# A change to a kernel

A Trainium2 kernel in Tile. Each change is traced through the code before it is run; then its result is given, and at the end why.

## The inputs

From the reference program:

~~~python
D_MODEL = 2048
BATCH = 1
SEQ = 512
DEPTH = 1
HEAD_DIM = 64
MIX_WIDTH = D_MODEL
N_HEADS_A = (MIX_WIDTH // 2) // HEAD_DIM
N_HEADS_B = (MIX_WIDTH // 2) // HEAD_DIM
WIDTH_A = N_HEADS_A * HEAD_DIM
WIDTH_B = N_HEADS_B * HEAD_DIM
IN_WIDTH = 4 * WIDTH_A + 4 * WIDTH_B
DILATED_CONFIGS = ((128, 1), (512, 4), (2048, 16))
NUM_BUCKETS = 32
T5_MAX_DISTANCE = 1024
GRID_W = 64
NA_ROWS = 8
NA_COLS = 16
NA_COL_BLOCKS = GRID_W // NA_COLS
NA_KEY_COLS = 2 * NA_COLS
DEEPNORM_ALPHA = (2.0 * DEPTH) ** 0.25
DEEPNORM_BETA = (8.0 * DEPTH) ** -0.25
LN_EPS = 1e-5
NEG_INF = -1e30
kernel_name = "hybrid_dilated_neighbourhood_encoder"
_drawn_inputs = setup_inputs
def setup_inputs(seed: int = 0) -> dict:
    key = jax.random.key(seed)
    ks = jax.random.split(key, 7)
    x = jax.random.normal(ks[0], (BATCH, SEQ, D_MODEL), jnp.float32)
    col_scale = np.ones((IN_WIDTH,), np.float32)
    col_scale[2 * WIDTH_A:3 * WIDTH_A] = DEEPNORM_BETA
    col_scale[4 * WIDTH_A + 2 * WIDTH_B:4 * WIDTH_A + 3 * WIDTH_B] = DEEPNORM_BETA
    w_in = (jax.random.normal(ks[1], (DEPTH, D_MODEL, IN_WIDTH), jnp.float32)
            * D_MODEL ** -0.5 * jnp.asarray(col_scale))
    w_out = jax.random.normal(ks[2], (DEPTH, MIX_WIDTH, D_MODEL), jnp.float32) * (MIX_WIDTH ** -0.5 * DEEPNORM_BETA)
    t5_bias = jax.random.normal(ks[3], (NUM_BUCKETS, N_HEADS_A), jnp.float32) * 0.5
    na_rpb = jax.random.normal(ks[4], (DEPTH, N_HEADS_B, 2 * NA_ROWS - 1, 2 * NA_COLS - 1), jnp.float32) * 0.5
    ln_gain = 1.0 + 0.05 * jax.random.normal(ks[5], (DEPTH, D_MODEL), jnp.float32)
    ln_bias = 0.02 * jax.random.normal(ks[6], (DEPTH, D_MODEL), jnp.float32)
    return {"x": x, "w_in": w_in, "w_out": w_out, "t5_bias": t5_bias,
            "na_rpb": na_rpb, "ln_gain": ln_gain, "ln_bias": ln_bias}
def setup_inputs(seed=0):
    import zlib
    import numpy as np
    out = dict(_drawn_inputs(seed))
    spreads = {}
    factors = {'t5_bias': 7.82, 'na_rpb': 6.29, 'ln_bias': 2.785}
    for name, (base, spread) in spreads.items():
        noise = np.random.default_rng([zlib.crc32(name.encode()), seed]).standard_normal(out[name].shape)
        drawn = base * np.exp(spread * noise) if base else spread * noise
        out[name] = __import__('jax').numpy.asarray(drawn.astype(out[name].dtype))
    for name, factor in factors.items():
        out[name] = (out[name] * factor).astype(out[name].dtype)
    return out
~~~

## The kernel

This version passes the check below. Parts that the changes do not touch are left out, as marked.

~~~python
import numpy as np
import concourse.bass as bass
import concourse.tile as tile
from concourse import mybir
F32 = mybir.dt.float32
F32R = mybir.dt.float32r
BF16 = mybir.dt.bfloat16
AF = mybir.ActivationFunctionType
ALU = mybir.AluOpType
D = 2048
S = 512
H = 16
KT = D // 128
PAIRS = 8
# ... lines 15 to 20 left out
ROW = 1024
WARM = 6
HALF = 256
# ... lines 24 to 30 left out
def _bucket_rows():
    delta = np.arange(-511, 512)
    n = np.abs(delta)
    mult = (n <= 64) * 1.0 + (n <= 256) * (n % 4 == 0) + (n % 16 == 0)
    rows = np.zeros((33, ROW), np.float32)
    rows[_buckets(delta), np.arange(1023)] = -1.0
# ... lines 37 to 48 left out
def _view(t, offset, dims):
    return bass.AP(tensor=t.tensor, offset=t.offset + offset, ap=dims)
BLOCKS = (("k", 0), ("q", 0), ("v", 0), ("k", 1), ("q", 1), ("v", 1))
ORDER = [(m % 2, m // 2) for m in range(2 * PAIRS)]
EARLY, MID = 4, 4
AWAKE = 9
BIAS = ((0, 24), (192, 32), (448, 24))
BW = 640
def hybrid_layer(tc, xT, xn, w_in, w_early, w_mid, w_gate, w_out, t5x, brow, rpb, cmask, eye, gain, lbias, out):
    nc = tc.nc
    from contextlib import ExitStack
    with ExitStack() as ctx:
        const = ctx.enter_context(tc.tile_pool(name="const", bufs=1))
        arena = ctx.enter_context(tc.tile_pool(name="arena", bufs=1))
        small = ctx.enter_context(tc.tile_pool(name="small", bufs=4))
        dram = ctx.enter_context(tc.tile_pool(name="dram", bufs=1, space=bass.MemoryType.DRAM))
        pacc = ctx.enter_context(tc.tile_pool(name="pacc", bufs=4, space=bass.MemoryType.PSUM))
        pss = ctx.enter_context(tc.tile_pool(name="pss", bufs=2, space=bass.MemoryType.PSUM))
        pst = ctx.enter_context(tc.tile_pool(name="pst", bufs=2, space=bass.MemoryType.PSUM))
        def f(ap):
            return ap.bitcast(F32)
        def split(raw, hi, lo):
            nc.scalar.activation(hi, raw, AF.Copy)
            nc.vector.tensor_tensor(lo, raw, f(hi), ALU.subtract)
        sizes = {"x": 1024, "s": 2048, "c": 1024, "n": 512, "r": 1024, "h": 1024, "t": 1024, "b": 1152, "u": 1024}
        def slot(tag, dtype=F32, name=None):
            return arena.tile([128, sizes[tag[0]]], dtype, name=name or tag, tag=tag)
        class Ring:
            def __init__(self, *tags):
                self.tags, self.n = tags, 0
            def next(self, name, dtype=F32):
                tag = self.tags[self.n % len(self.tags)]
                self.n += 1
                return slot(tag, dtype, name)
        def bank(pool, name):
            tag = {id(pacc): "acc", id(pss): "sc", id(pst): "pt"}[id(pool)]
            return pool.tile([128, 512], F32, name=name, tag=tag)
        halves = Ring(*(f"h{i}" for i in range(6)))
        ring_b = Ring("b0", "b1")
        def load_split(ring, src, width=1024):
            raw = ring.next("wraw")[:, :width]
# ... lines 90 to 95 left out
        idle = bank(pss, "sc")
        for _ in range(WARM):
# ... lines 98 to 106 left out
        y_d = dram.tile([PAIRS, 128, 2, S], F32, name="y_d")
        t_d = dram.tile([4, 4, 128, 1024], F32, name="t_d")
        rc_d = dram.tile([2 * PAIRS, 8, 128], F32, name="rc_d")
        v_d = [dram.tile([PAIRS, 128, 4, 256], F32, name=f"v{g}_d") for g in range(2)]
        def prep_a():
# ... lines 112 to 116 left out
            row = ring_b.next("bias")
            def rows():
# ... lines 119 to 132 left out
        def prep_b(g):
            held = []
            def rows():
# ... lines 136 to 160 left out
        X = [slot(f"x{k}", F32R, f"xk{k}").rearrange("p (s q) -> p s q", s=2) for k in range(KT)]
# ... lines 162 to 166 left out
        def operand(i, k):
            src, off = {1: (X, 0), 7: (X, HALF), 2: (X, 0), 4: (X, HALF), 5: (A5, 0), 6: (A6, 0), 3: (A3, 0)}[i]
# ... lines 169 to 213 left out
        def plain_block(src):
            ring = Ring("r8", "r9", "t4", "t5", "t6", "t7")
            sums = Ring("t0", "t1")
            accs = [bank(pacc, "acc") for _ in range(EARLY)]
            width = 128 * EARLY
            def mms(n, k, w, j, c=slice(0, S)):
                h, l = X[k][:, 0, c], X[k][:, 1, c]
                m = slice(128 * j, 128 * j + 128)
                acc = accs[j][:, c]
# ... lines 223 to 225 left out
            raws, last = [], []
            for i in range(8):
                xr = slot(f"r{i}", F32, "xraw")[:, :1024].rearrange("p (s q) -> p s q", s=2)
                raws.append(xr)
                for s in range(2):
                    k, n = i + 8 * s, 2 * i + s
                    if n == 0:
                        raw = ring.next("wraw")
# ... lines 234 to 284 left out
        def strassen_block(src, kind, g, hooks):
            base = len(jobs)
            units, tiles = (2, 1) if kind == "s" else (4, 2)
            def load(q, tags):
                def run():
                    for u in range(units):
                        raw = slot(tags[u], F32, "braw")
# ... lines 292 to 295 left out
            def product(i, pool, q, other=None, onto=None):
                accs = [] if onto is None else onto
                first, skip = onto is None, onto is not None
                def add(u):
                    if other is not None:
                        nc.vector.tensor_tensor(raws[q][u], raws[q][u], raws[other][u], ALU.add)
                def high(u):
                    h = halves.next("wh", F32R)
                    nc.scalar.activation(h, raws[q][u], AF.Copy)
                    return h
                def low(u, h):
                    l = halves.next("wl", F32R)
                    nc.vector.tensor_tensor(l, raws[q][u], f(h), ALU.subtract)
                    return h, l
                def run(u, h, l):
                    if u == 0 and first:
                        accs.extend(bank(pool, "acc") for _ in range(tiles))
                    if kind == "s":
                        for kk in range(4):
                            k = 4 * u + kk
                            ah, al = operand(i, k)
                            for n in range(2):
                                c = slice(256 * kk + 128 * n, 256 * kk + 128 * n + 128)
                                o = accs[0][:, HALF * n:HALF * n + HALF]
                                nc.tensor.matmul(o, h[:, c], ah, start=first and k == 0 and n == 0, stop=False, skip_group_check=skip)
                                nc.tensor.matmul(o, h[:, c], al, start=False, stop=False, skip_group_check=skip)
                                nc.tensor.matmul(o, l[:, c], ah, start=False, stop=k == 7 and n == 1, skip_group_check=skip)
                    for t in range(2 if kind != "s" else 0):
                        for kk in range(2):
                            k = 2 * u + kk
                            ah, al = operand(i, k)
                            c = slice(512 * kk, 512 * kk + 512)
                            q = slice(128 * t, 128 * t + 128)
                            nc.tensor.matmul(accs[t], ah[:, q], h[:, c], start=first and k == 0, stop=False, skip_group_check=skip)
                            nc.tensor.matmul(accs[t], al[:, q], h[:, c], start=False, stop=False, skip_group_check=skip)
                            nc.tensor.matmul(accs[t], ah[:, q], l[:, c], start=False, stop=k == 7, skip_group_check=skip)
                    if u == units - 1:
                        next(hooks, lambda: None)()
                jobs.extend((lambda u=u: add(u), lambda u=u: high(u), lambda h, u=u: low(u, h),
                             lambda h, l, u=u: run(u, h, l)) for u in range(units))
                return accs
            def at(product_, u, fn):
                behind.setdefault(base + units * product_ + u, []).append(fn)
# ... lines 339 to 346 left out
            p1 = product(1, pss, 0)
            p5 = product(5, pacc, 0, 1)
# ... lines 349 to 363 left out
            def combine_(t):
                r1, u3, w, c22 = (pair(n)[t] for n in ("r1", "u3", "w", "c22"))
# ... lines 366 to 368 left out
            def last(name, t):
                r1, w = pair("r1")[t], pair("w")[t]
# ... lines 371 to 377 left out
            home = {"c22": "c22", "c11": "u3", "c12": "r1", "c21": "w"}
# ... lines 379 to 384 left out
            def put(name, ch, half, t):
                o = p1[t] if name == "c11" else pair(home[name])[t]
                if kind == "v":
                    store_v(g, ch, half, t, o)
                    return
                sg = vst.next("sg")[:, :512]
                silu(sg, o)
                for n in range(2):
                    nc.sync.dma_start(sg_d[EARLY + 2 * ch + n][:, HALF * half:HALF * half + HALF], sg[:, HALF * n:HALF * n + HALF])
# ... lines 394 to 402 left out
        def run_blocks():
            ready = []
            for n in range(-4, len(jobs) + 8):
# ... lines 406 to 414 left out
                if 0 <= n < len(jobs):
                    jobs[n][3](*ready.pop(0))
        def sum_weights(n, u, kk):
            c, two = slice(512 * kk, 512 * kk + 512), []
            def load():
                two.extend(slot(f"b{m}", F32, "wsum")[:, :1024].rearrange("p (s q) -> p s q", s=2) for m in range(2))
                for m, q in enumerate((0, 8, 12, 4)):
                    nc.gpsimd.dma_start(two[m // 2][:, m % 2], w_out[q + u][:, c])
            def put(m):
                a, b = two
                o, p = ((a[:, 0], a[:, 1]), (a[:, 1], b[:, 0]), (b[:, 0], a[:, 0]), (b[:, 1], b[:, 0]))[m]
                nc.vector.tensor_tensor(o, o, p, ALU.add)
                nc.gpsimd.dma_start(t_d[m][u][:, c], o)
            behind.setdefault(n, []).append(load)
            for m in range(4):
                behind.setdefault(n + (5, 7, 8, 9)[m], []).append(lambda m=m: put(m))
        plain_block(w_early)
        tables = [lambda: None] * 4 + prep_b(0) + prep_b(1)
        hooks = {0: [lambda: None, prep_a()] + [lambda h=h: prep_heads(h) for h in range(0, 16, 4)], **dict(zip((1, 2, 3), (tables[:7], tables[7:14], tables[14:])))}
        for i, (kind, g) in enumerate(BLOCKS):
            strassen_block(w_in[16 * i:16 * i + 16], kind, g, iter(hooks.get(i, ())))
            if i == 0:
                for k in range(8):
                    behind.setdefault(4 + k, []).append(lambda k=k: split(late[k // 4][:, k % 4], A3[k][:, 0], A3[k][:, 1]))
            if i == 3:
                strassen_block(w_mid, "s", None, iter(()))
        for n, start in enumerate((93, 103, 113, 123, 133, 143, 153, 163)):
            sum_weights(start, n // 2, n % 2)
        with tc.manual_schedule(engines={mybir.EngineType.PE, mybir.EngineType.DVE, mybir.EngineType.Activation}):
            run_blocks()
        back = slot("s0", F32, "xback").rearrange("p (k q) -> p k q", k=8)
        for k in range(8):
            nc.sync.dma_start(back[:, k], xT[2 * k][:, HALF:])
            split(back[:, k], X[k][:, 0, HALF:], X[k][:, 1, HALF:])
        sg_out, sg_ring, rc_ring, y_ring = Ring("n6"), Ring("n8", "n9"), Ring("n10"), Ring("n5", "n7", "n11")
        stream = [w_gate[i] for i in range(2 * (2 * PAIRS - EARLY - MID))] + [w_out[8 * dc + u] for dc in (2, 3) for u in range(4)]
        left = [0] * len(stream)
        stream += [w_out[u] for u in range(4)]
        raw_ring, raws, ready, lows_due = Ring("r8", "r9", "c0", "c1"), [], [], []
        step, tasks = [-PROLOGUE], {}
        held = []
        def later(k, fn, dve=False):
            tasks.setdefault(step[0] + k, []).append((fn, dve))
        def prepare():
            while lows_due:
                low = lows_due.pop(0)
                low()
                held[:] = [h for h in held if h[1] is not low]
            while stream and len(raws) < 4:
                raws.append(raw_ring.next("wraw"))
                nc.sync.dma_start(raws[-1], stream.pop(0))
            if not left:
                return
            left.pop()
            raw = raws.pop(0)
            h, l = halves.next("wh", F32R), halves.next("wl", F32R)
            ready.append((h, l))
            later(1, lambda: nc.scalar.activation(h, raw, AF.Copy))
            def low():
                if not done:
                    nc.vector.tensor_tensor(l, raw, f(h), ALU.subtract)
                    done.append(True)
            done = []
            lows_due.append(low)
            later(1 if step[0] % 4 else 2, low, 1)
        def next_weight():
            prepare()
            return ready.pop(0)
        s_ring, p_ring = Ring("n0", "n1"), Ring("n2", "n3", "n4")
        orders = "p (h b q) -> p b h q", "p (b h q) -> p b h q"
        def gate_unit(j):
            acc = bank(pacc, "acc")
            for u in range(2):
                wh, wl = next_weight()
                for n, (w, s) in enumerate(((wh, 0), (wh, 1), (wl, 0))):
                    for k in range(8):
                        nc.tensor.matmul(acc, w[:, k * 128:k * 128 + 128], X[8 * u + k][:, s],
# ... lines 492 to 494 left out
            def second():
                nc.vector.scalar_tensor_tensor(sg, sg, 1.0, acc, op0=ALU.add, op1=ALU.mult)
                nc.gpsimd.dma_start(sg_d[j], sg)
            later(0, lambda: nc.scalar.activation(sg, acc, AF.Tanh, scale=0.5))
            later(1, second, 1)
        lows = []
        for i in range(2):
            ql = slot(f"t{4 * i + 3}", F32R, "ql").rearrange("p (a n) -> p a n", a=2)
            nc.gpsimd.memset(f(ql), 0.0)
            lows.append(ql)
        def load_kq(i):
            g, j = ORDER[i]
            t0 = 4 * (i % 2)
            kt = slot(f"t{t0}", F32R, "k").rearrange("p (a n) -> p a n", a=2)
            qt = slot(f"t{t0 + 1}", F32R, "q").rearrange("p (a n) -> p a n", a=2)
            ql = lows[i % 2]
            nc.sync.dma_start(f(kt.rearrange("p a n -> p (a n)")), k_d[g][j].rearrange("c s a q -> (c s) (a q)"))
            for a in range(2):
                nc.sync.dma_start(f(qt[:, a]), _view(q_d[g], (256 * j + 64 * a) * S, [[S, 64], [0, 2], [1, S]]))
            nc.sync.dma_start(f(ql[0:128:2]), q_d[g][j][1].rearrange("(a c) q -> c a q", a=2))
            loaded[i] = qt, ql, kt
        def load_v(i):
            g, j = ORDER[i]
            vv = slot(f"t{4 * (i % 2) + 2}", F32R, "vv").rearrange("p (b e) -> p b e", b=4)
            if g == 0:
                nc.sync.dma_start(f(vv.rearrange("p b e -> p (b e)")), v_d[g][j].rearrange("p b e -> p (b e)"))
            else:
                at = j * 128 * 1024
                for p0, c0, n, col, blk in ((0, 0, 4, 8, 0), (64, 0, 3, 0, 1), (64, 3, 1, 0, 0)):
                    nc.sync.dma_start(f(vv[p0:p0 + 64, c0:c0 + n].rearrange("p b e -> p (b e)")),
                                      _view(v_d[g], at + 1024 * col + 256 * blk,
# ... lines 526 to 530 left out
        def softmax(sc, bias, n, grp, i, col, to=0, p=None):
            s = s_ring.next("s")
            p = p_ring.next("p") if p is None else p
            mn = small.tile([128, 1], F32, name="mn", tag="mn")
            if col == 0:
                dens[i] = small.tile([128, 8], F32, name="den", tag="den")
            den = dens[i][:, col:col + 1]
            flat = (s[:, :n], sc[:, :n])
            if grp == 1:
                flat = (t.rearrange("p (r c) -> p r c", r=8) for t in flat)
            nc.vector.tensor_tensor_reduce(*flat, bias, 1.0, 3e38, ALU.add, ALU.min, mn)
# ... lines 542 to 551 left out
        two, outers = [slot(f"b{i}", F32, "biases") for i in range(2)], []
        for t in two:
            outers.append((t[:, 640:896], t[:, 896:1152]))
            nc.gpsimd.memset(t[:, 640:704], 0.0)
            nc.gpsimd.memset(t[:, 1088:1152], 0.0)
        def load_bias(h):
            g, _, _, hg = head(h)
# ... lines 559 to 562 left out
        def scores(n):
            h, b = divmod(n, 4)
            g, i, a, _ = head(h)
            qt, ql, kt = loaded[i]
            cols = slice(128 * b, 128 * b + 128)
            sc = bank(pss, "sc")
            o, ko = sc, kt[:, a]
            if g:
                rows = "p (r w) -> p r w"
                c0, w = COLS[b]
                o = sc[:, :8 * w].rearrange(rows, r=8)
                ko = ko.rearrange(rows, r=8)[:, :, c0:c0 + w]
            nc.tensor.matmul(o, qt[:, a, cols], ko, start=True, stop=False)
            nc.tensor.matmul(o, ql[:, a, cols], ko, start=False, stop=True)
            if g == 0:
                p, exponent = softmax(sc, biases[h][:, 48 - 16 * b:560 - 16 * b], 512, 0, i, 4 * a + b)
# ... lines 579 to 582 left out
            p, exponent = softmax(sc, biases[h][:, at:at + 8 * w].rearrange(rows, r=8), 8 * w, 1, i, 4 * a + b,
# ... lines 584 to 586 left out
        def turn(n):
            h, b = divmod(n, 4)
            p, nch = probs.pop(n)
            if b == 0:
                turned[h] = slot("s0", F32R, "th"), slot("s1", F32R, "tl")
            pt = bank(pst, "pt").rearrange("p (k q) -> p k q", k=4)
# ... lines 593 to 598 left out
            nc.scalar.activation(th, pt[:, :nch], AF.Copy)
# ... lines 600 to 602 left out
        def values(h):
            g, i, a, _ = head(h)
            vv = vs[i]
            pv = bank(pss, "pv")
            parts = near if g else full
            for m, src in enumerate(turned.pop(h)):
                for n, (kc, q0, q1, at) in enumerate(parts):
                    o, w = pv[:, q0:q1], src[:, at:at + q1 - q0]
                    if g and kc == 3:
                        o = pv.rearrange("p (b q) -> p b q", b=4)[:, 0::3]
                        w = src[:, 0:1024].rearrange("p (s q) -> p s q", s=8)[:, 0::7]
                    nc.tensor.matmul(o, vv[:, kc, a], w, start=m == 0 and n == 0, stop=m == 1 and n == 3)
            if a == 0:
                yt[i] = y_ring.next("y")
            me, other = slice(64 * a, 64 * a + 64), slice(64 - 64 * a, 128 - 64 * a)
            return pv[me], pv[other], yt[i][me], tmp[me]
# ... lines 619 to 628 stand in the diff
                rc = rc_ring.next("rc")
# ... lines 630 to 636 stand in the diff
        def gated(i):
            y = yt[i].rearrange("p (h q) -> p h q", h=2)
            def divide():
                nc.vector.tensor_tensor(yt[i], yt[i], rcs[i], ALU.mult)
                divided.add(i)
                later(0, high)
            def high():
                t = slot(y_tags[i], F32R, "yk").rearrange("p (h s q) -> p h s q", h=2, s=2)
                yk.append(t)
                nc.scalar.activation(t[:, :, 0], y, AF.Copy, scale=0.5)
                nc.gpsimd.dma_start(y_d[i % PAIRS][:, i // PAIRS], yt[i])
                hold(2, lambda: low(t))
            def low(t):
                nc.vector.scalar_tensor_tensor(t[:, :, 1], y, 0.5, f(t[:, :, 0]), op0=ALU.mult, op1=ALU.subtract)
                split_y.add(i)
            hold(2, divide)
        y_tags = [f"r{i}" for i in range(8)] + [f"x{i}" for i in range(6)] + ["x14", "x15"]
        yk, z, split_y, divided = [], [], set(), set()
        st = [small.tile([128, 4 + i // 3, 6], F32, name=f"st{i}", tag=f"st{i}", bufs=1) for i in range(4)]
        def out_mms(acc, t, u, wh, wl, first, last, part=slice(0, 512)):
            c = slice(t % 2 * 128, t % 2 * 128 + 128)
            for kk in range(2):
                k = 2 * u + kk
                assert k in split_y
                wk = slice(kk * 512 + part.start, kk * 512 + part.stop)
                for n, (s, w) in enumerate(((0, wh), (1, wh), (0, wl))):
                    nc.tensor.matmul(acc[:, part], yk[k][:, t // 2, s, c], w[:, wk], start=first and kk == 0 and n == 0,
                                     stop=last and kk == 1 and n == 2)
                    yield
        xl = {}
        def put(dc, t, acc, op=ALU.add):
            nc.vector.scalar_tensor_tensor(z[t][dc], xl[t, dc], ALPHA, acc, op0=ALU.mult, op1=op)
        def load_x(t):
            two = slot(f"x{7 + 2 * t}", F32, "xl").rearrange("p (d q) -> p d q", d=2)
            xl[t, 2], xl[t, 3] = two[:, 0], two[:, 1]
            nc.sync.dma_start(two.rearrange("p d q -> p (d q)"), xn[128 * t:128 * t + 128, 1024:2048])
        def out_first(dc):
            if dc == 2:
                for t in range(4):
                    two = slot(f"x{6 + 2 * t}", F32, f"z{t}").rearrange("p (s q) -> p s q", s=2)
                    z.append([None, None, two[:, 0], two[:, 1]])
            accs = []
            for u in range(4):
                wh, wl = next_weight()
                for t in range(4):
                    if u == 0:
                        accs.append(bank(pacc, "acc"))
                    yield from out_mms(accs[t], t, u, wh, wl, u == 0, u == 3)
                    if u == 3 and dc == 2:
                        later(0, lambda t=t: put(dc, t, accs[t]))
                    elif u == 3:
                        at(1 + t, lambda t=t: put(dc, t, accs[t]))
# ... lines 689 to 693 left out
        tmp, row = (lambda t: (t[:, :512], t[0:8, 512:640]))(slot("u0", F32, "tmp"))
        filler = fillers()
        def fill(n):
            for _ in range(n):
                next(filler, None)
        def hold(rank, fn):
            held.insert(sum(r <= rank for r, _ in held), (rank, fn))
        def behind_min(n):
            for _ in range(min(n, len(held))):
                held.pop(0)[1]()
        def close():
            for fn, dve in tasks.pop(step[0], ()):
                if dve and 0 <= step[0]:
                    hold(dve, fn)
                else:
                    fn()
            step[0] += 1
# ... lines 711 to 718 stand in the diff
            W[m] = slot(f"t{m % 4}", F32, "lraw") if m % 8 > 3 else raw_ring.next("lraw")
            nc.sync.dma_start(W[m], late_tiles[m])
        def factor(i, k):
            if i in (1, 2, 4):
                k += 8 if i != 1 else 0
                assert k in split_y
                o = yk[k][:, 1 if i == 4 else 0]
            else:
                assert (i, k) in cut_y
                o = {7: yk[k][:, 1], 5: c1[k]}.get(i)
                if i in (3, 6):
                    o = c23[k][:, :, slice(0, HALF) if i == 6 else slice(HALF, S)]
            return o[:, 0], o[:, 1]
        def convert(m):
            def high():
                h = halves.next("wh", F32R)
                nc.scalar.activation(h, W[m], AF.Copy)
                return h
            def low(h):
                l = halves.next("wl", F32R)
                nc.vector.tensor_tensor(l, W[m], f(h), ALU.subtract)
                return h, l
            if m + 8 < len(late_tiles):
                at(len(jobs) - 1, lambda: fetch(m + 8))
            return high, low
        def product(i, pool, m0, upon=None):
            accs = [] if upon is None else upon
            first, skip = upon is None, upon is not None
            def run(w, u):
                if u == 0 and first:
                    accs.extend(bank(pool, "acc") for _ in range(2))
                for t in range(2):
                    for kk in range(2):
                        k = 2 * u + kk
                        ah, al = factor(i, k)
                        c = slice(512 * kk, 512 * kk + 512)
                        m = slice(128 * t, 128 * t + 128)
                        for n, (a, b) in enumerate(((ah, w[0]), (al, w[0]), (ah, w[1]))):
                            nc.tensor.matmul(accs[t], a[:, m], b[:, c], start=first and k == 0 and n == 0, stop=n == 2 and k == 7,
                                             skip_group_check=skip)
            for u in range(4):
                jobs.append((*convert(m0 + u), lambda w, u=u: run(w, u)))
            return accs
        def second_half(dc, m0):
            accs, now = [], []
            def run(w, u, ts):
                for t in ts:
                    if u == 4:
                        accs.append(bank(pacc, "acc"))
                    for _ in out_mms(accs[t], t, u, *w, u == 4, u == 7):
                        pass
            def first(w, u):
                now[:] = [w]
                run(w, u, (0, 1))
            for u in range(4, 8):
                jobs.append((*convert(m0 + u - 4), lambda w, u=u: first(w, u)))
                jobs.append((None, None, lambda w, u=u: run(now[0], u, (2, 3))))
            return accs
        def project(n):
            if n + 2 < len(jobs) and jobs[n + 2][0]:
                h = jobs[n + 2][0]()
# ... lines 780 to 786 stand in the diff
                fn()
            if n + 2 < len(jobs):
                ready_w.append(jobs[n + 2][1](h) if jobs[n + 2][0] else None)
            if n >= 0:
# ... lines 791 to 801 stand in the diff
            nc.vector.tensor_tensor(a, y4[:, 0:2], y4[:, 1::2], ALU.subtract)
            nc.vector.tensor_tensor(b[:, 0], a[:, 1], y4[:, 0], ALU.subtract)
            nc.vector.tensor_tensor(b[:, 1], y4[:, 2], b[:, 0], ALU.add)
            c1.append(slot(c1_tags[i], F32R, "c1").rearrange("p (s q) -> p s q", s=2))
            if i < 4 and i % 2 == 0:
                t = slot(f"s{i // 2}", F32R, "c23").rearrange("p (n s q) -> p n s q", n=2, s=2)
                c23.extend((t[:, 0], t[:, 1]))
            elif i >= 4:
                c23.append(slot(f"x{2 * i - 1}", F32R, "c23").rearrange("p (s q) -> p s q", s=2))
            cut_y[i] = [(a[:, 0], yk[i][:, 1]), (a[:, 1], c1[i]), (b.rearrange("p n q -> p (n q)"), c23[i])]
        def high_y(i):
            for src, to in cut_y[i]:
                nc.scalar.activation(to[:, 0], src, AF.Copy, scale=0.5)
        def low_y(i):
            for src, to in cut_y[i]:
                nc.vector.scalar_tensor_tensor(to[:, 1], src, 0.5, f(to[:, 0]), op0=ALU.mult, op1=ALU.subtract)
            cut_y.update(((p, i), True) for p in (7, 5, 6, 3))
        def late_x(dc, t):
            xl[t, dc] = xr.next("xl")
            nc.sync.dma_start(xl[t, dc], xn[128 * t:128 * t + 128, 512 * dc:512 * dc + 512])
        def home(tag, dc, *ts):
            two = slot(tag, F32, "z").rearrange("p (s q) -> p s q", s=2)
            for m, t in enumerate(ts):
                z[t][dc] = two[:, m]
        def onto(dc, t, acc):
            nc.vector.tensor_tensor(z[t][dc], acc, z[t][dc], ALU.add)
        def stats(dc, t):
            nc.vector.bn_stats(st[t][:, dc], z[t][dc])
        def done(dc, t, acc):
            onto(dc, t, acc)
            stats(dc, t)
        gb, bb, wts, parts = [], [], {}, {}
        def copy(name, tag, t, acc):
            if name not in parts:
                two = slot(tag, F32, "part")[:, :1024].rearrange("p (s q) -> p s q", s=2)
                parts[name] = [two[:, 0], two[:, 1]]
            nc.scalar.activation(parts[name][t], acc[t], AF.Copy)
        def gains():
            for tiles, src, first, some in ((gb, gain, 0, range(4)), (bb, lbias, 1, (3,))):
                for i in some:
                    t = slot(f"n{first + i}", F32, "gain")
                    nc.sync.dma_start(t, _view(src, 512 * i, [[0, 128], [1, 512]]))
# ... lines 844 to 850 stand in the diff
                for _ in out_mms(acc, t, u, *wts[u], u == 4, u == 7):
                    pass
            accs3[t] = acc
        def finish(dc, t, acc, part=slice(0, 512), n=None):
            nc.vector.tensor_tensor(z[t][dc][:, part], acc[:, part], z[t][dc][:, part], ALU.add)
            nc.vector.bn_stats(st[t][:, dc if n is None else n], z[t][dc][:, part])
        def norm(t):
            mv = small.tile([128, 2], F32, name="mv", tag="mv")
            rs = small.tile([128, 1], F32, name="rs", tag="rs")
            nm = small.tile([128, 1], F32, name="nm", tag="nm")
            def centre(i):
                zt = z[t][i]
                nc.vector.scalar_tensor_tensor(zt, zt, mv[:, 0:1], gb[i], op0=ALU.subtract, op1=ALU.mult)
# ... lines 864 to 874 stand in the diff
            nc.vector.reciprocal(rs, rs)
            rescale(1)
# ... lines 877 to 896 stand in the diff
            at(n, lambda i=i: combine_y(i))
            at(n + 1, lambda i=i: high_y(i))
            at(n + 2, lambda i=i: low_y(i))
        at(16, lambda: home("t4", 0, 0, 1))
        at(22, lambda: home("t6", 1, 0, 1))
        at(29, lambda: home("t5", 1, 2, 3))
# ... lines 903 to 910 stand in the diff
            at(24, lambda t=t: late_x(1, t + 2))
            at(26, lambda t=t: late_x(0, t + 2))
# ... lines 913 to 924 stand in the diff
        engines = {mybir.EngineType.PE, mybir.EngineType.SP, mybir.EngineType.DVE, mybir.EngineType.Activation, mybir.EngineType.Pool}
        with tc.manual_schedule(engines=engines):
            prepare()
            for _ in range(3):
                close()
            while step[0] < 0:
                fill(7)
                close()
            for n in range(132):
                b, i = n % 4, n // 8
                mixing = n % 4 == 2 and 6 <= n <= 130
                amount = ((4, 5, 3, 5) if n < 80 else (4, 4, 3, 4))[b]
                if b == 0 and n < 124:
                    load_bias(n // 4 + 1)
# ... lines 939 to 945 left out
                if mixing:
# ... lines 947 to 951 left out
                    nc.scalar.activation(t, theirs, AF.Copy)
                    nc.vector.tensor_tensor(y, mine, t, ALU.add)
# ... lines 954 to 964 left out
                if n >= 8 and n % 8 == 0:
                    later(0, lambda i=i: nc.vector.reciprocal(dens[i - 1], dens[i - 1]))
                if n >= 8 and n % 8 == 2:
                    share(i - 1)
                if n >= 8 and n % 8 == 4:
                    later(0, lambda i=i: gate(i - 1), 4)
                if n % 8 == 1 and 2 <= i < 2 * PAIRS:
                    gated(i - 2)
                if n % 8 == 7 and i >= 2 * PAIRS - 1:
                    gated(i - 1)
                if n >= 80 and n % 4 == 0 and n < 96:
                    load_x((n - 80) // 4)
                if n == 125:
                    while stream:
                        raws.append(raw_ring.next("wraw"))
                        nc.sync.dma_start(raws[-1], stream.pop(0))
# ... lines 981 to 1004 stand in the diff
            rs = small.tile([128, 1], F32, name="rs", tag="rs")
# ... lines 1006 to 1015 stand in the diff
                queue = queues.pop(0)
                queues.append(queue)
                queue.dma_start(out[384:512, 512 * i + part.start:512 * i + part.stop], zt)
            whole = slice(0, 512)
            nc.vector.reciprocal(rs, rs)
            nc.vector.scalar_tensor_tensor(nm, mv[:, 0:1], -1.0, rs, op0=ALU.mult, op1=ALU.mult)
            nc.vector.tensor_copy(nms[:, 0:2], nm.to_broadcast([128, 2]))
            nc.vector.tensor_tensor(nms[:, 2:3], nm, f(nms[:, 0:1]), ALU.subtract)
            flat = bank(pst, "pt")[0:8, 0:128]
            nc.tensor.transpose(flat, f(nms), ident)
            shifts = []
            left = slot("h0", F32R, "lnleft")[0:8, 0:128]
            nc.scalar.activation(left, flat, AF.Copy)
            for i in (2, 0, 1):
                c = bank(pacc, "acc")
                nc.tensor.matmul(c, left[0:5], rows[i][0:5], start=True, stop=True)
                shifts.append(c)
            centre(3)
            rescale(3, whole, bb[0])
            rescale(2, whole, shifts[0])
# ... lines 1036 to 1065 stand in the diff
def _weights(w_in, w_out):
    w = w_in.reshape(KT, 128, 8192)
    def wide(m, c):
        a = m[:, :, c:c + 512].reshape(8, 2, 128, 512)
        return a.transpose(0, 2, 1, 3).reshape(8, 128, 1024)
    def narrow(c):
        a = w[:, :, c:c + 128].reshape(2, 8, 128, 128)
        return a.transpose(0, 2, 1, 3).reshape(2, 128, 1024)
    order = [i + 8 * s for i in range(8) for s in range(2)]
    gate = [4096 * g + 3072 + 128 * j for g, j in ORDER]
    early = np.concatenate([w[order][:, :, c:c + 128] for c in gate[:EARLY]], axis=2)
    blocks = []
    for kind, g in BLOCKS:
        c = 4096 * g + 1024 * "qkv".index(kind)
        half = [w[8 * i:8 * i + 8, :, c + 512 * j:c + 512 * j + 512].reshape(4, 2, 128, 512) for i in range(2) for j in range(2)]
        blocks.append(np.concatenate(half).transpose(0, 2, 1, 3).reshape(16, 128, 1024))
    wo = w_out.reshape(KT, 128, D)[[8 * g + j for g, j in ORDER]]
    mid = []
    for i in range(2):
        for j in range(2):
            a = np.concatenate([w[8 * i:8 * i + 8, :, c:c + 128] for c in gate[EARLY + 2 * j:EARLY + 2 * j + 2]], axis=2)
            mid.append(a.reshape(2, 4, 128, 256).transpose(0, 2, 1, 3).reshape(2, 128, 1024))
    return (np.concatenate(blocks), early, np.concatenate(mid), np.concatenate([narrow(c) for c in gate[EARLY + MID:]]),
            np.concatenate([wide(wo, 512 * i) for i in range(4)]))
def kernel(x, w_in, w_out, t5_bias, na_rpb, ln_gain, ln_bias):
    import concourse.bacc as _bacc
    from concourse.bass_utils import run_bass_kernel_spmd as _run
    x, w_in, w_out, t5_bias, na_rpb, ln_gain, ln_bias = (
        np.asarray(a) for a in (x, w_in, w_out, t5_bias, na_rpb, ln_gain, ln_bias))
    xs = x.reshape(8, 4, 16, D).transpose(1, 0, 2, 3).reshape(S, D)
    wi, we, wm, wg, wo = _weights(w_in[0], w_out[0])
    arrays = {
# ... lines 1098 to 1103 left out
        "w_out": wo,
# ... lines 1105 to 1109 left out
        "gain": np.ascontiguousarray(ln_gain.reshape(1, D)),
        "lbias": np.ascontiguousarray(ln_bias.reshape(1, D)),
# ... lines 1112 to 1122 left out
~~~

## The check

Each version is built for the chip and then run in the instruction-level simulator with its race detector on. The run must end, and the outputs must be finite and agree with the reference within bounds. A version can fail by a data race, a semaphore race, a deadlock, NaN or inf, wrong values, a read of memory that it has not written, or a refusal by the build. The simulator fills memory that was never written with NaN and refuses most reads of bytes that still belong to an earlier tile. Tile gives a tile its slot at its first write; tiles of one tag take their slots in the order in which the code first writes them, while other ready work may be reordered; a deadlock over slots is found when the kernel is built.

## Change 1, to the kernel above

~~~diff
--- before.py
+++ after.py
@@ -619,10 +619,6 @@
         def share(i):
             turn8 = bank(pst, "pt")[0:8, 0:128]
             nc.tensor.transpose(turn8, dens[i], ident)
-            def send():
-                nc.scalar.activation(row, turn8, AF.Copy)
-                nc.gpsimd.dma_start(rc_d[i], row)
-                later(1, spread)
             def spread():
                 while held and i > 0 and i - 1 not in divided:
                     behind_min(1)
@@ -630,7 +626,9 @@
                 for a in range(2):
                     nc.gpsimd.dma_start(rc[64 * a:64 * a + 64], _view(rc_d, 1024 * i + 512 * a, [[0, 64], [1, 512]]))
                 rcs[i] = rc
-            later(0, send)
+            nc.scalar.activation(row, turn8, AF.Copy)
+            nc.gpsimd.dma_start(rc_d[i], row)
+            later(1, spread)
         def gate(i):
             yp = yt[i].rearrange(orders[1], b=4, h=2)
             nc.vector.tensor_tensor(yp, yp, sgs[i].rearrange(orders[0], b=4, h=2), ALU.mult)
@@ -711,8 +709,8 @@
         W, jobs, at_job, ready_w = {}, [], {}, []
         c1, c23, cut_y = [], [], {}
         late_tiles = [w_out[m] for m in (*range(8), *range(20, 24))]
-        late_tiles += [t_d[m][u] for m in (2, 0, 1) for u in range(4)]
-        late_tiles += [w_out[m] for m in (*range(12, 16), *range(28, 32))] + [t_d[3][u] for u in range(4)]
+        late_tiles += [t_d[m][u] for m in (2, 0, 1) for u in range(4)] + [w_out[m] for m in range(12, 16)]
+        late_tiles += [t_d[3][u] for u in range(4)] + [w_out[m] for m in range(28, 32)]
         def at(n, *fns):
             at_job.setdefault(n, []).extend(fns)
         def fetch(m):
@@ -780,7 +778,7 @@
             if n >= 0:
                 if n == 0:
                     later(0, lambda: gate(2 * PAIRS - 1), 4)
-                if n == 3:
+                if n == 5:
                     gated(2 * PAIRS - 1)
                 behind_min(99)
             for fn in at_job.pop(n, ()):
@@ -791,11 +789,11 @@
                 jobs[n][2](ready_w.pop(0))
                 close()
         yr, xr = Ring("b0", "b1"), Ring("n8", "n9", "n10", "n11")
-        c01r, c23r = Ring("n8", "n9"), Ring("n10", "n11")
+        c01r, c23r = Ring("n8", "n9"), Ring("n11", "n10")
         c1_tags = ("n0", "n1", "n2", "n3", "n4", "n6", "n5", "n7")
         def again(i):
             cut_y[i] = yr.next("ysum")[:, :1024].rearrange("p (n q) -> p n q", n=4)
-            nc.sync.dma_start(cut_y[i].rearrange("p n q -> p (n q)"), y_d[i].rearrange("p n q -> p (n q)"))
+            nc.gpsimd.dma_start(cut_y[i].rearrange("p n q -> p (n q)"), y_d[i].rearrange("p n q -> p (n q)"))
         def combine_y(i):
             y4 = cut_y[i]
             a, b = (r.next("csum").rearrange("p (n q) -> p n q", n=2) for r in (c01r, c23r))
@@ -844,7 +842,7 @@
                     tiles.append(t)
         def last_weight(u):
             wts[u + 4] = [slot(f"r{2 * u + m}", F32R, "wlast") for m in range(2)]
-            split(W[28 + u], *wts[u + 4])
+            split(W[32 + u], *wts[u + 4])
         def third(t):
             acc = bank(pacc, "acc")
             for u in range(4, 8):
@@ -864,11 +862,11 @@
             def rescale(i):
                 zt = z[t][i]
                 if t == 2 and i == 3:
-                    nc.vector.scalar_tensor_tensor(zt, zt, rs, bb[0], op0=ALU.mult, op1=ALU.add)
+                    last.append(lambda: nc.vector.scalar_tensor_tensor(zt, zt, rs, bb[0], op0=ALU.mult, op1=ALU.add))
                 else:
                     nc.scalar.activation(zt, zt, AF.Copy, scale=rs)
                     nc.gpsimd.dma_start(zt, _view(lbias, 512 * i, [[0, 128], [1, 512]]), accum_op=ALU.add)
-                nc.sync.dma_start(out[t * 128:t * 128 + 128, 512 * i:512 * i + 512], zt)
+                last.append(lambda: nc.sync.dma_start(out[t * 128:t * 128 + 128, 512 * i:512 * i + 512], zt))
             nc.vector.bn_aggr(mv, st[t])
             nc.scalar.activation(rs, mv[:, 1:2], AF.Sqrt, bias=eps)
             centre(1)
@@ -877,20 +875,39 @@
             for i in (0, 2, 3):
                 centre(i)
                 rescale(i)
-        accs3 = {}
+            while last and t < 2:
+                last.pop(0)()
+        def load_shift():
+            raw = slot("u0", F32, "lnraw")
+            for i, src in enumerate((gain, lbias)):
+                nc.sync.dma_start(raw[:, 12 * i:12 * i + 12].rearrange("p (c j) -> p c j", c=3),
+                                  _view(src, 0, [[4, 128], [512, 3], [1, 4]]))
+            rows.append(raw)
+        def split_shift():
+            parts = slot("s0", F32R, "lnparts")
+            split(rows.pop()[:, :24], parts[:, :24], parts[:, 24:48])
+            rows.append(parts)
+        def spread_shift():
+            parts = rows.pop()
+            groups = slot("s1", F32R, "lnrows")
+            rows.extend(groups[:, 512 * i:512 * i + 512] for i in range(3))
+            for r, at_ in enumerate((0, 24, 0, 12, 36)):
+                for c in range(3):
+                    nc.sync.dma_start(f(rows[c][r:r + 1]), f(parts[:, at_ + 4 * c:at_ + 4 * c + 4]))
+        accs3, last = {}, []
         p1 = product(1, pss, 0)
         p2 = product(2, pst, 4)
         o2 = second_half(2, 8)
         product(6, None, 12, p1)
-        p5 = product(5, pst, 16)
+        p5 = product(5, pacc, 16)
         product(7, None, 20, p1)
-        p3 = product(3, pacc, 24)
+        p3 = product(3, pst, 24)
+        product(4, None, 28, p1)
         for t in range(2):
             jobs.extend(((None, None, lambda w, t=t: third(t)), (None, None, lambda w: None)))
         for u in range(4):
-            at(29 + u, lambda u=u: last_weight(u))
-        product(4, None, 32, p1)
-        starts = (4, 6, 7, 9, 11, 12, 14, 15)
+            at(31 + u, lambda u=u: last_weight(u))
+        starts = (4, 6, 7, 9, 10, 12, 13, 14)
         for i, n in enumerate(starts):
             at(starts[i - 2] + 1 if i > 1 else 0, lambda i=i: again(i))
         for i, n in enumerate(starts):
@@ -903,8 +920,10 @@
         at(24, gains)
         for t in range(2):
             at(4 + t, lambda t=t: copy("r1", "u0", t, p1))
-            at(15, lambda t=t: late_x(0, t), lambda t=t: late_x(1, t))
-            at(17 + t, lambda t=t: put(0, t, parts["r1"][t]), lambda t=t: done(0, t, p2[t]))
+            at(18, lambda t=t: late_x(0, t), lambda t=t: late_x(1, t))
+            at(17 + t, lambda t=t: onto(2, t, o2[t]))
+            at(20 + t, lambda t=t: stats(2, t), lambda t=t: put(0, t, parts["r1"][t]))
+            at(21 + t, lambda t=t: done(0, t, p2[t]))
             at(20 + t, lambda t=t: copy("w", "b0", t, p1))
             at(22 + t, lambda t=t: put(1, t, parts["w"][t], ALU.subtract))
             at(24 + t, lambda t=t: onto(1, t, p5[t]))
@@ -913,12 +932,18 @@
             at(28 + t, lambda t=t: copy("u", "b1", t, p1))
             at(29 + t, lambda t=t: put(1, t + 2, parts["u"][t], ALU.subtract), lambda t=t: done(1, t + 2, p5[t]))
             at(32 + t, lambda t=t: done(1, t, p3[t]))
-        for t in range(4):
-            at((21, 22, 23, 25)[t], lambda t=t: done(2, t, o2[t]))
-        at(34, lambda: done(3, 0, accs3[0]), lambda: norm(0))
-        at(36, lambda: done(3, 1, accs3[1]), lambda: norm(1))
-        for i in (2, 1):
-            at(33 - i, lambda i=i: nc.vector.tensor_tensor(z[3][i], z[3][i], gb[i], ALU.mult))
+            at(36, lambda t=t: put(0, t + 2, p1[t]), lambda t=t: stats(0, t + 2))
+        for t in (2, 3):
+            at(24 + t, lambda t=t: done(2, t, o2[t]))
+        at(36, lambda: home("t7", 0, 2, 3))
+        at_job[36].insert(0, at_job[36].pop())
+        at(38, lambda: done(3, 0, accs3[0]), lambda: norm(0))
+        for i, n in ((2, 34), (1, 35), (0, 37)):
+            at(n, lambda i=i: nc.vector.tensor_tensor(z[3][i], z[3][i], gb[i], ALU.mult))
+        rows = []
+        at(30, load_shift)
+        at(34, split_shift)
+        at(35, spread_shift)
         load_kq(0)
         load_bias(0)
         load_v(0)
@@ -981,24 +1006,12 @@
                     W.update(enumerate(raws))
                     for m in range(4, 8):
                         fetch(m)
-                if n in (129, 131):
-                    project((n - 133) // 2)
+                if n in (127, 129):
+                    project((n - 131) // 2)
                 close()
             fill(400)
             for n in range(len(jobs)):
                 project(n)
-        def shift_rows():
-            raw, parts = slot("u0", F32, "lnraw"), slot("s0", F32R, "lnparts")
-            for i, src in enumerate((gain, lbias)):
-                nc.sync.dma_start(raw[:, 12 * i:12 * i + 12].rearrange("p (c j) -> p c j", c=3),
-                                  _view(src, 0, [[4, 128], [512, 3], [1, 4]]))
-            split(raw[:, :24], parts[:, :24], parts[:, 24:48])
-            groups = slot("s1", F32R, "lnrows")
-            groups = [groups[:, 512 * i:512 * i + 512] for i in range(3)]
-            for r, at in enumerate((0, 24, 0, 12, 36)):
-                for c in range(3):
-                    nc.sync.dma_start(f(groups[c][r:r + 1]), f(parts[:, at + 4 * c:at + 4 * c + 4]))
-            return groups
         def last_norm(rows):
             t = 3
             mv = small.tile([128, 2], F32, name="mv", tag="mv")
@@ -1006,10 +1019,12 @@
             nm = small.tile([128, 1], F32, name="nm", tag="nm")
             nc.vector.bn_aggr(mv, st[t])
             nc.scalar.activation(rs, mv[:, 1:2], AF.Sqrt, bias=eps)
+            for fn in last:
+                fn()
             def centre(i):
                 zt = z[t][i]
                 nc.vector.scalar_tensor_tensor(zt, zt, mv[:, 0:1], gb[i], op0=ALU.subtract, op1=ALU.mult)
-            queues = [nc.sync, nc.scalar]
+            queues = [nc.scalar, nc.sync]
             def rescale(i, part, by):
                 zt = z[t][i][:, part]
                 nc.vector.scalar_tensor_tensor(zt, zt, rs, by, op0=ALU.mult, op1=ALU.add)
@@ -1036,30 +1051,26 @@
             rescale(0, whole, shifts[1])
             for part in (slice(0, 256), slice(256, 512)):
                 rescale(1, part, shifts[2][:, part])
-        rows = shift_rows()
-        nms = small.tile([128, 8], F32R, name="nms", bufs=1)
-        nc.gpsimd.memset(f(nms), 1.0)
-        for t in (2, 3):
-            acc = bank(pacc, "acc")
-            cuts = (slice(0, 256), slice(256, 512)) if t == 3 else (slice(0, 512),)
-            accs = [acc] if len(cuts) == 1 else [acc, bank(pss, "sc")]
-            for o, part in zip(accs, cuts):
-                for u in range(4, 8):
-                    list(out_mms(o, t, u, *wts[u], u == 4, u == 7, part))
-            if t == 3:
-                idle = bank(pss, "sc")
-                for _ in range(AWAKE):
-                    nc.tensor.matmul(idle, yk[8][:, 0, 0, 0:128], wts[4][0][:, 0:512], start=True, stop=True)
-            with tc.manual_schedule(engines={mybir.EngineType.DVE}):
+        with tc.manual_schedule(engines=engines):
+            nms = small.tile([128, 8], F32R, name="nms", bufs=1)
+            nc.gpsimd.memset(f(nms), 1.0)
+            for t in (2, 3):
+                acc = bank(pacc, "acc")
+                cuts = (slice(0, 256), slice(256, 512)) if t == 3 else (slice(0, 512),)
+                accs = [acc] if len(cuts) == 1 else [acc, bank(pss, "sc")]
+                for o, part in zip(accs, cuts):
+                    for u in range(4, 8):
+                        list(out_mms(o, t, u, *wts[u], u == 4, u == 7, part))
                 if t == 2:
-                    home("t7", 0, 2, 3)
-                    for m in range(2):
-                        put(0, m + 2, p1[m])
-                        stats(0, m + 2)
-                    nc.vector.tensor_tensor(z[3][0], z[3][0], gb[0], ALU.mult)
+                    done(3, 1, accs3[1])
+                    norm(1)
+                else:
+                    idle = bank(pss, "sc")
+                    for _ in range(AWAKE):
+                        nc.tensor.matmul(idle, yk[8][:, 0, 0, 0:128], wts[4][0][:, 0:512], start=True, stop=True)
                 for m, part in enumerate(cuts):
                     finish(3, t, accs[m], part, 3 + m)
-                if t < 3:
+                if t == 2:
                     norm(t)
                 else:
                     last_norm(rows)
~~~

### Trace

1. The diff, in order.
- `share`: the copy of `turn8` to `row` and its store to `rc_d[i]` leave `send` and run at once; `spread` stays one step later. Touches pst bank, `row` in u0, n10.
- `late_tiles`: `w_out[12:16]`, then `t_d[3]`, then `w_out[28:32]`.
- `gated(15)` moves from job 3 to job 5.
- `c23r` becomes n11, n10; `again` moves to the Pool queue; `last_weight` reads `W[32 + u]`.
- `norm`: stores go into list `last`, flushed for t<2. Three shift functions replace `shift_rows` (u0, s0, s1).
- Products: p5 to pacc, p3 to pst, product 4 before `third`; new `starts` and `at` times.
- `project(-2)`, `project(-1)` move to n=127, 129. `last_norm` runs `last`; output queues swap; the tail sits in a manual schedule of all engines.

2. `share`: the transpose writes `turn8`, the activation reads it next. Formerly `send` ran in the close of n and asked `later(1, spread)` before `step[0] += 1`, so `spread` ran in the close of n+1. `later(1, spread)` from the body gives the same step. For i=15 that is n=130 and 131. `row` exists, and its earlier DMA read is a tracked access. Closed.

3. Job numbers: p1 0-3 (m 0-3), p2 4-7 (m 4-7), o2 8-15 (m 8-11, two jobs each), product 6 16-19 (m 12-15), p5 20-23 (m 16-19), product 7 24-27 (m 20-23), p3 28-31 (m 24-27), product 4 32-35 (m 28-31), third 36-39. The list is 8+4+12+4+4+4 = 36 tiles: m 24-27 `w_out[12:16]` for product 3, m 28-31 `t_d[3]` for product 4, m 32-35 `w_out[28:32]`. The weights match their products.

4. Is `W[32]` loaded in time and its buffer free? `convert(24)` is made for job 28, so `fetch(32)` stands at 27. 32%8=0 takes `raw_ring`, the slot of W[24], converted in `project(26)`. The split is at 31. Last: `fetch(35)` at 30, W[27] converted in 29, split at 34. For m=28, tag t0: W[20] is converted in 22, `fetch(28)` at 23. `last_weight` writes r0-r7, the tags of yk[0..7], last read through `{7: yk[k][:, 1]` in job 27. `third` at 36 follows 34. Closed.

5. Early projects. At n=125 `W.update(enumerate(raws))` and fetch 4-7 run, so W[0] exists at 127 and W[1] at 129. The halves ring holds three pairs. Does `project(-1)` take a pair that the filler still reads? `PROLOGUE` and the fill lines are left out. If a few filler matmuls remained, the activation would wait for PE's reads of the old tile. The printed share transpose at n=130 needs a reciprocal traced in the close of 128, ahead of that activation. No printed line makes a cycle. `fetch(8)` at -1 takes W[0]'s slot, already converted in -2.

6. `gated(15)` at 5: `behind_min(99)` runs `divide`, the close runs `high`, project 6 runs `low`, adding 15 to `split_y`. First read of k=15 is `factor(2, 7)` in job 7. `gate(15)` is held in the close of 0 and runs in project 1, before the divide. The divide reads rcs[15] in n10. `combine_y(0)` at 4 now takes n11 and `combine_y(1)` at 6 takes n10, after the divide. n11 was yt[14] (14%3=2); `gated(14)` is called at n=129, so its divide, high and low are through by project 1 or so. Closed by `Ring("n11", "n10")`.

7. New starts 4,6,7,9,10,12,13,14. `again` at 0,0,5,7,8,10,11,13. Reuse of b0/b1: combine 0 at 4 then again 2 at 5; combine 5 at 12 then again 7 at 13. The c rings reuse after two: `low_y(5)` at 14 against `combine_y(7)` at 14; the loop over i appends `low_y(5)` first. `low_y(7)` at 16 precedes job 16. y_d[7] is stored in the close of 5 and loaded at 13. The Trainium skill says DMAs on one queue are not ordered by it; the order here rests on Tile's tracked semaphore over `y_d`, a Tile DRAM tile. DMA from Pool with equal dtypes is legal.

8. PSUM. pss: p1 copied at 4-5, 20-21, 28-29, read by `put` at 36, each after the product that ends at 3, 19, 27, 35 and before the next accumulation. pst: p2 is read at 21-22, p3 starts at 28. pacc: the o2 banks are free at 17, 18, 26, 27; p5 at 20 needs two, freed at 17 and 18. p5 is read last at 29-30; `third` takes two banks at 36 and 38, the tail takes p5's. The pss banks of the tail follow `put` at 36. No bank is awaited behind its own reader. Groups of different live tiles never share a bank, so `first_mm` clearing, which the Trainium skill's PSUM page states as bank-wide, harms none.

9. The x tiles: at 18 n8, n9, n10, n11 hold (0,0), (1,0), (0,1), (1,1) as (dc,t); their csum readers ended at 16. Reads at 20, 22, 21, 23. At 24 n8, n9 are reused, at 26 n10, n11: all after those reads. `gains` at 24 takes n0-n4; c1 there is read last in job 22.

10. Sums: z[0..1][0] get `home` at 16, put 20-21, p2 21-22. z[..][2] for t=0,1: onto 17-18, stats 20-21; t=2,3 at 26-27. Row 0 of t=2,3: is `home("t7")` before the put? `at_job[36].insert(0, at_job[36].pop())` moves it first. At 37 the list holds the gain multiply, after put and stats of t=3 at 36. Gains for i=2, 1 at 34, 35 follow stats at 27, 30. No statistic sees multiplied data.

11. Shift rows: u0 held r1, read last at 21; load at 30, split at 34 into s0, whose c23 is read last in job 28, spread at 35 into s1. `rows` passes raw, parts, then three groups; `last_norm` reads partitions 0-4, and the five `r` values write exactly those. `rows` and `last` are bound before any deferred call.

12. Norms: `norm(0)` at 38 follows done(1,0) at 32 and accs3[0] from 36. accs3[1] comes from job 38 and is used after the loop. `norm(2)` leaves four stores and one DVE op in `last`, the op ahead of its store. mv and rs have four buffers and four users. `for fn in last` runs all before the end. The waits in the tail close no cycle: each is for work written earlier, and `flat` waits for p3, freed by 33.

13. Weighing: no printed line yields a missing writer, an early reuse or a wrong operand. The riskiest new access is `combine_y` on n10 and n11 beside the later `gated(15)`, closed by the swapped ring order. What stays unseen is the filler count around n=129. The forecast is a pass.

Verdict before the run: it passes the check (chance of passing: 84 in 100).

### Result

The version passed the check. It also gave the right result on a Trainium2 chip.

## Why change 1 passed

A near version deadlocked:

~~~text
DeadlockException: Deadlock detected!
Tile ysum_8654 (needed by I-8655, InstDMACopy from kernel.py::796) is waiting for a slot of tag 'b0' of pool 'arena' (bufs=1); all of that tag's slots are held by ysum_8541.
Tile lraw_8652 (needed by I-8653, InstDMACopy from kernel.py::718) is waiting for a slot of tag 't2' of pool 'arena' (bufs=1); all of that tag's slots are held by lraw_8435.
Tile csum_8624 (needed by I-8626, InstTensorTensor from kernel.py::801) is waiting for a slot of tag 'n10' of pool 'arena' (bufs=1); all of that tag's slots are held by rc_8534.
If the tiles on a line above must be live at the same time, raise bufs= for their tag or give some of them another tag.
[cut]
~~~

From that version to this one:

~~~diff
--- before.py
+++ after.py
@@ -790,5 +790,5 @@
                 close()
         yr, xr = Ring("b0", "b1"), Ring("n8", "n9", "n10", "n11")
-        c01r, c23r = Ring("n8", "n9"), Ring("n10", "n11")
+        c01r, c23r = Ring("n8", "n9"), Ring("n11", "n10")
         c1_tags = ("n0", "n1", "n2", "n3", "n4", "n6", "n5", "n7")
         def again(i):
~~~

The rule comes from the code and the build message: each `arena` tag has one slot, and DVE keeps code order inside `tc.manual_schedule`. A tile that DVE writes first therefore cannot take a slot whose last reader stands later on DVE.

The tight place is n10. `rc_ring = Ring("n10")` puts rcs[15] there, and its last reader is `divide`. The call `gated(2 * PAIRS - 1)` now sits at n == 5, so `behind_min(99)` issues that divide in project 5. `combine_y(0)` runs in project 4.

In the near version `Ring("n10", "n11")` gives it n10, so the csum write waits for a divide behind it on the same engine. The message says this: csum_8624 waits for n10, held by rc_8534. The ysum and lraw lines are likely consequences: `again(2)` wants b0 from `combine_y(0)`, and a later `fetch` wants a raw tile that is not yet converted.

`Ring("n11", "n10")` gives project 4 the slot of yt[14], whose users come earlier. n10 is first wanted by `combine_y(1)` in project 6, after the divide.

The kernel before the change also had n10 first. `if n == 3` protected it, since the divide came in project 3.

The trace in hindsight. The forecast was right. Step 6 decided it: `combine_y(0)` at 4 takes n11, the divide runs at 5, and `combine_y(1)` at 6 takes n10. One detail there is false: "`gated(14)` is called at n=129". At n=129 i is 16, which fails `2 <= i < 2 * PAIRS`; the call comes at n=127 through `n % 8 == 7 and i >= 2 * PAIRS - 1`. The conclusion holds, with more room. The recounted job numbers, 36 tiles and fetch times agree with the code. Step 5 rested on `PROLOGUE` and fill lines that are left out; the build and run settle that no deadlock arises at n=127 or 129.

To carry over. When a last read is moved later on an engine with manual order, list the slots of single-buffer tags it holds and check that the next tile of each tag is first written after it. Here a ring's starting tag alone decided between a pass and a deadlock.
